# A change to a kernel

A Trainium2 kernel in raw Bass. Each change is traced through the code before it is run; then its result is given, and at the end why.

## The inputs

From the reference program:

~~~python
D_MODEL = 2048
BATCH = 1
SEQ = 256
DEPTH = 2
N_EVEN = (DEPTH + 1) // 2
N_ODD = DEPTH // 2
RMS_EPS = 1e-6
HG_HEADS = 8
HG_KDIM = 128
HG_VDIM = D_MODEL // 2 // HG_HEADS
HG_CHUNK = 64
HG_K_TOTAL = HG_HEADS * HG_KDIM
HG_V_TOTAL = HG_HEADS * HG_VDIM
SB_HEADS = 8
SB_HEAD_DIM = D_MODEL // 2 // SB_HEADS
SB_BLOCK = 128
SB_TOTAL = SB_HEADS * SB_HEAD_DIM
AB_SIZES = (HG_K_TOTAL, HG_K_TOTAL, HG_V_TOTAL, HG_V_TOTAL, SB_TOTAL, SB_TOTAL, SB_TOTAL)
AB_IN_DIM = sum(AB_SIZES)
AB_SPLITS = tuple(int(v) for v in np.cumsum(AB_SIZES)[:-1])
MIX_WIDTH = HG_V_TOTAL + SB_TOTAL
POOL_WINDOWS = (2, 4, 8, 16)
N_POOL_GROUPS = len(POOL_WINDOWS)
POOL_GROUP = D_MODEL // N_POOL_GROUPS
FFN_HIDDEN = -(-8 * D_MODEL // (3 * 256)) * 256
kernel_name = 'hgrn2_stickbreak_pool_hybrid'
_drawn_inputs = setup_inputs
def setup_inputs(seed: int = 0) -> dict:
    key = jax.random.key(seed)
    ks = jax.random.split(key, 14)
    f32 = jnp.float32
    nrm = lambda k, shape, fan_in: jax.random.normal(k, shape, f32) * (fan_in ** -0.5)
    return {
        'x': jax.random.normal(ks[0], (BATCH, SEQ, D_MODEL), f32),
        'mix_norm': 1.0 + 0.02 * jax.random.normal(ks[1], (DEPTH, D_MODEL), f32),
        'ffn_norm': 1.0 + 0.02 * jax.random.normal(ks[2], (DEPTH, D_MODEL), f32),
        'final_norm': 1.0 + 0.02 * jax.random.normal(ks[3], (D_MODEL,), f32),
        'ab_w_in': nrm(ks[4], (N_EVEN, D_MODEL, AB_IN_DIM), D_MODEL),
        'lb_logits': 0.1 * jax.random.normal(ks[5], (N_EVEN + 1, HG_K_TOTAL), f32),
        'hg_out_norm': 1.0 + 0.02 * jax.random.normal(ks[6], (N_EVEN, HG_VDIM), f32),
        'ab_w_out': nrm(ks[7], (N_EVEN, MIX_WIDTH, D_MODEL), MIX_WIDTH),
        'pool_w': nrm(ks[8], (N_ODD, N_POOL_GROUPS, POOL_GROUP, POOL_GROUP), POOL_GROUP),
        'pool_scale': 1.0 + 0.02 * jax.random.normal(ks[9], (N_ODD, D_MODEL), f32),
        'ffn_w_gate': nrm(ks[10], (DEPTH, D_MODEL, FFN_HIDDEN), D_MODEL),
        'ffn_w_up': nrm(ks[11], (DEPTH, D_MODEL, FFN_HIDDEN), D_MODEL),
        'ffn_w_down': nrm(ks[12], (DEPTH, FFN_HIDDEN, D_MODEL), FFN_HIDDEN),
    }
def setup_inputs(seed=0):
    import zlib
    import numpy as np
    out = dict(_drawn_inputs(seed))
    spreads = {}
    factors = {'mix_norm': 2.741,
     'ffn_norm': 3.272,
     'final_norm': 2.939,
     'lb_logits': 8.0,
     'hg_out_norm': 6.301,
     'pool_scale': 4.78}
    for name, (base, spread) in spreads.items():
        noise = np.random.default_rng([zlib.crc32(name.encode()), seed]).standard_normal(out[name].shape)
        drawn = base * np.exp(spread * noise) if base else spread * noise
        out[name] = __import__('jax').numpy.asarray(drawn.astype(out[name].dtype))
    for name, factor in factors.items():
        out[name] = (out[name] * factor).astype(out[name].dtype)
    return out
~~~

## The kernel

This version passes the check below. Parts that the changes do not touch are left out, as marked.

~~~python
from contextlib import ExitStack, contextmanager
from dataclasses import dataclass
import concourse.bass as bass
from concourse import mybir
F32 = mybir.dt.float32
F32R = mybir.dt.float32r
U32 = mybir.dt.uint32
ALU = mybir.AluOpType
ACT = mybir.ActivationFunctionType
AX = mybir.AxisListType
P = 128
TOKENS = 256
D = 2048
DT = D // P
FFN = 5632
HEADS = 8
PAIRS = HEADS // 2
EPS = 1e-6
RING = 4
AHEAD = 3
COLS = 256
DEPTH = 8
SLOT = DEPTH * COLS
QA, FA, IA, GA, QB, KB, VB = (1024 * n for n in range(7))
UNITS = (3, 2, 2, 2, 2)
WIDE = 512
WINDOWS = (2, 4, 8, 16)
GROUPS = len(WINDOWS)
SPILL = 16
HG_LINKS = 30
LEVELS = 7
S_V, J_V = (0, 12), (0, 5)
S_QK, J_QK = (4, 8, 16, 20), (1, 3, 6, 8)
HG_SLOTS, HG_JOBS = 8, 4
S_HG, J_HG = 24, 10
X_HG = 2 * PAIRS
S_OUTB, J_OUTB = S_HG + HG_SLOTS * PAIRS, J_HG + HG_JOBS * PAIRS
S_OUTA, J_OUTA = S_OUTB + 8, J_OUTB + 4
UNIT_ALL = sum(UNITS)
BLOCK, BLOCK_SUMS = 6, 4
FFN_SLOTS = 12 * UNIT_ALL + 6 * len(UNITS)
FFN_JOBS = 6 + 5 * len(UNITS)
S_FFN0, J_FFN0 = S_OUTA + 8, J_OUTA + 4
S_POOL, J_POOL = S_FFN0 + FFN_SLOTS, J_FFN0 + FFN_JOBS
S_FFN1, J_FFN1 = S_POOL + GROUPS, J_POOL + GROUPS
SLOTS, JOBS = S_FFN1 + FFN_SLOTS, J_FFN1 + FFN_JOBS
T_OUT, T_H0 = 0, 4
T_POOL = T_H0 + UNIT_ALL
T_MIX = T_POOL + 4
T_H1 = T_MIX + 4
T_HIDDEN = (T_H0, T_H1)
N_MIX0, N_FFN0, N_MIX1, N_FFN1, N_FINAL = range(5)
V_MIX, V_FFN, V_LB, V_HGN, V_ALL = 0, 32, 64, 80, 81
# ... lines 54 to 68 left out
    def first(self):
        return self.a == 1
    @property
    def homes(self):
        return (1, 0) if self.first else (0, 1)
    @property
    def final(self):
        return self.a + 2 == UNIT_ALL
PAIR_DOWN = ((0, 0), (1, 0), (0, 1), (1, 1), (2, 0), (2, 1), (3, 0), (3, 1))
AFTER = {4: 0, 5: 1, 6: 2}
# ... lines 79 to 95 left out
LAYERS = (ffn_groups(S_FFN0, J_FFN0, 0), ffn_groups(S_FFN1, J_FFN1, 1))
assert LAYERS[0][-1].down[-1][0] + 1 == S_POOL and LAYERS[1][-1].down[-1][0] + 1 == SLOTS
assert LAYERS[0][-1].j_down + 4 == J_POOL and LAYERS[1][-1].j_down + 4 == JOBS
BLOCK_OF = {k + i: (k, i) for groups in LAYERS for g in groups for k in g.blocks for i in range(BLOCK)}
def block_index(s0):
    return [k for groups in LAYERS for g in groups for k in g.blocks].index(s0)
def range_of(s0):
    return block_index(s0) % 2
# ... lines 104 to 108 left out
def places():
    free = [(s % RING, s + 1) for s in range(S_FFN0 - RING, S_FFN0)]
    laps, out, s = [S_FFN0 // RING] * RING, {}, S_FFN0
    def take():
        at, lo = free.pop(0)
        laps[at] += 1
        return Place(at, lo, laps[at])
    while s < SLOTS:
        if s in BLOCK_OF:
            out[s] = b11, b12, b22, b21 = [take() for _ in range(4)]
            free += [(b22.at, s + 3), (b11.at, s + (5 if range_of(s) == 0 else 4)), (b12.at, s + 5), (b21.at, s + 6)]
            s += BLOCK
        else:
            out[s] = [take()]
            free.append((out[s][0].at, s + 1))
            s += 1
    return out
PLACES = places()
SOURCE = (0, 0, 2, 0, 1, 3)
def split_at(t):
    return t % RING if t < S_FFN0 else (t - S_FFN0) % AHEAD
def split_free(t):
    return t + 1 - (AHEAD if t >= S_FFN0 + AHEAD else RING)
assert S_FFN0 % RING == 0
SUM_FOR = {1: 1, 3: 3, 4: 2, 5: 4}
STORES = ((0, 3 * WIDE, D), (2 * WIDE, 3 * WIDE, D))
class Count:
    def __init__(self, base, stride=0, i=0):
        self.base, self.stride, self.i = base, stride, i
    def __add__(self, k):
        return Count(self.base + k, self.stride, self.i)
    def times(self, k):
        return Count(self.base * k, self.stride * k, self.i)
    def lap(self):
        return Count(self.base // RING, self.stride // RING, self.i)
    @property
    def place(self):
        assert self.stride % RING == 0
        return self.base % RING
    @property
    def parity(self):
        assert self.stride % 2 == 0
        return self.base % 2
    @property
    def value(self):
        return self.base + self.i * self.stride if self.stride else self.base
def need(eng, semaphore, count):
    v = count.value if isinstance(count, Count) else count
    if not (isinstance(v, int) and v <= 0):
        eng.wait_ge(semaphore, v)
class Chain:
    def __init__(self, eng, sem):
        self.eng, self.sem, self.base, self.n, self.used = eng, sem, 0, 0, 0
    def link(self, ins):
        ins.then_inc(self.sem, 1)
        self.n += 1
    def settle(self):
        self.eng.wait_ge(self.sem, self.base + self.n)
    @contextmanager
    def loop(self, first, end, per):
        start = self.base + self.n
        with self.eng.Fori(first, end) as i:
            self.base, self.n = i * per + (start - first * per), 0
            yield i
            assert self.n == per, f"{self.n} links in a loop's body"
        self.base, self.n = start + (end - first) * per, 0
def one(tile):
    v = tile.value if isinstance(tile, Count) else tile
    return slice(v, v + 1) if isinstance(v, int) else bass.ds(v, 1)
def both(tile):
    v = tile.value
    return slice(v, v + 2) if isinstance(v, int) else bass.ds(v, 2)
def tiles_of(p):
    return both(p.times(2))
def trunk(nc, x, mix_norm, ffn_norm, final_norm, ab_w_in, lb_logits, hg_out_norm, ab_w_out,
          pool_w, pool_scale, w_gate, w_up, w_down, out):
    with ExitStack() as ctx:
        def sb(name, shape, dt=F32):
            return ctx.enter_context(nc.sbuf_tensor(name, shape, dt))
        def sem(name):
            return ctx.enter_context(nc.semaphore(name))
        def semaphores(name, n):
            return [sem(f"{name}{i}") for i in range(n)]
        raw = sb("raw", [P, RING, SLOT])
        hi = sb("hi", [P, RING, SLOT], F32R)
        lo = sb("lo", [P, RING, SLOT], F32R)
        xn = sb("xn", [P, 2, D])
        act = sb("act", [P, DT, 2, TOKENS], F32R)
        mid = sb("mid", [P, DT, 2, TOKENS], F32R)
        ident = sb("ident", [P, P])
        ones = sb("ones", [P, P])
        ones_r = sb("ones_r", [P, P], F32R)
        vecs = sb("vecs", [P, V_ALL + 1])
        eps = vecs[:, V_ALL:V_ALL + 1]
        rows_in = sb("rows_in", [P, 2 * P])
        vrows = rows_in[:, 0:P]
        squares = rows_in[:].bitcast(mybir.dt.bfloat16)
        small = sb("small", [P, 38])
        lbs = small[:, 0:16].rearrange("p (n k) -> p n k", n=2)
        norms = small[:, 16:26].rearrange("p (n h) -> p n h", n=5)
        rows = norms[:, N_MIX0, :]
        ssq = small[:, 26:34].rearrange("p (h m) -> p h m", h=2)
        z_scale = small[:, 34:38].rearrange("p (n h) -> p n h", n=2)
        work = sb("work", [P, 7376])
        rstd = work[:, 6416:6672]
        rstd2 = rstd.unsqueeze(1).to_broadcast((P, 2, TOKENS))
        cross = work[:, 5904:6416].rearrange("p (c t) -> p c t", c=2)
        tri = work[:, 6672:6928].rearrange("p (c t) -> p c t", c=2)
        lmask = work[:, 6928:7376].rearrange("p (l j) -> p l j", l=LEVELS)
        def pair(a):
            return work[:, a:a + 512].rearrange("p (c t) -> p c t", c=2)
        q, k, vT = pair(0), pair(512), pair(1024)
        values = work[:, 1024:2048].rearrange("p (h s v) -> p h s v", h=4, s=2)
        vnat = work[:, 1536:2048].rearrange("p (h s v) -> p h s v", h=2, s=2)
        att = work[:, 2048:2816].rearrange("p (h b t) -> p h b t", h=2, b=3)
        att_sb = work[:, 2048:2816].rearrange("p (h t) -> p h t", h=2)
        att_own = work[:, 2048:2560].rearrange("p (g t) -> p g t", g=4)
        att_cross = work[:, 2560:2816].rearrange("p (h t) -> p h t", h=2)
# ... lines 227 to 240 left out
        def sums_view(a):
            return a.rearrange("p (u d h t) -> p u d h t", u=2, d=4, h=2)
        mid_sums = mid[:, 8:16, :, :].rearrange("p k c t -> p (k c t)")
        sums = [[sums_view(mid_sums[:, 2048 * c:2048 * (c + 1)]) for c in range(2)],
                [sums_view(a[:, AHEAD, :]) for a in (hi, lo)]]
        def kept_view(a):
            return work[:, a:a + 1024].rearrange("p (d h t) -> p d h t", d=4, h=2)
        x_kept = [[[kept_view(3072), kept_view(4096)], [kept_view(5120), kept_view(6144)]],
                  [[kept_view(2048), kept_view(3072)], [kept_view(4096), kept_view(5120)]]]
        window = work[:, 5120:6656].rearrange("p (g t) -> p g t", g=GROUPS)
        across = work[:, 3072:5120]
        window_hi = hi[:, AHEAD, 0:GROUPS * 3 * P].rearrange("p (g t) -> p g t", g=GROUPS)
        window_lo = lo[:, AHEAD, 0:GROUPS * P].rearrange("p (g t) -> p g t", g=GROUPS)
        z_halves = [mid[:, 4 * n:4 * n + 4, :, :].rearrange("p k c t -> p (k c t)")
                    .rearrange("p (c h d) -> p c h d", c=2, h=2) for n in range(2)]
        main = ctx.enter_context(nc.psum_tensor("main", [P, 4, 512], F32))
        aux = ctx.enter_context(nc.psum_tensor("aux", [P, 4, 512], F32))
        def start_bank(n):
            tensor, at = ((aux, 0), (aux, 1), (aux, 2), (aux, 3), (main, 2), (main, 3), (aux, 0), (aux, 1))[n]
            return tensor[:, at, :].rearrange("p (c t) -> p c t", c=2)
        def bank(job):
            return main[:, 2 * job.parity:2 * job.parity + 2, :]
        bank_a, bank_b = main[:, 0:2, :], main[:, 2:4, :]
        bank_x, bank_q5, bank_q3, bank_q4 = (aux[:, n, :] for n in range(4))
        bank_q6, bank_p7 = main[:, 0, :], main[:, 1, :]
        x_loaded, raw_loaded = semaphores("x_loaded", 4), semaphores("raw_loaded", RING)
        out_scaled = semaphores("out_scaled", 5)
        last_half = sem("last_half")
        last_added = sem("last_added")
        ident_made = sem("ident_made")
        ones_made = sem("ones_made")
        pads_made = sem("pads_made")
        hi_ready = sem("hi_ready")
        cross_ready = sem("cross_ready")
        row_sq = sem("row_sq")
        row_rms = sem("row_rms")
        vec_T = sem("vec_T")
        vecs_ready = sem("vecs_ready")
        lb_diff = sem("lb_diff")
        lb_ready = sem("lb_ready")
# ... lines 281 to 333 left out
        sq_done = sem("sq_done")
        row_sum = sem("row_sum")
# ... lines 336 to 355 left out
        def _(sp):
            x_rows = x[0].rearrange("(h p) d -> p h d", p=P)
            def load_x(c):
                sp.dma_start(xn[:, :, WIDE * c:WIDE * (c + 1)], x_rows[:, :, WIDE * c:WIDE * (c + 1)]
                             ).then_inc(x_loaded[c], 16)
            def load(s, src, depth):
                need(sp, lo_ready, s + (1 - RING))
                size = depth * src.shape[-1]
                dst = raw[:, s.place, 0:size].rearrange("p (k c) -> p k c", k=depth)
                sp.dma_start(dst, src).then_inc(raw_loaded[s.place], 16)
            def block_rows(w, row, depth, col):
                return w[row:row + depth * P, bass.ds(col, COLS)].rearrange("(k p) c -> p k c", p=P)
            def wide_rows(w, row, col, depth=4):
                return w[row:row + depth * P, col:col + WIDE].rearrange("(k p) c -> p k c", p=P)
            def first_half(a):
                return raw[:, 0, 1024 * a:1024 * (a + 1)].rearrange("p (k c) -> p k c", k=2)
# ... lines 372 to 399 left out
            def place(p, src):
                sp.wait_ge(lo_ready, p.free)
                sp.dma_start(raw[:, p.at, :].rearrange("p (k c) -> p k c", k=4), src).then_inc(raw_loaded[p.at], 16)
            def gate_block(layer, g, k):
                for p, (row, u) in zip(PLACES[g.blocks[k]], ((0, 0), (0, 1), (1, 1), (1, 0))):
                    place(p, wide_rows(w_gate[layer], WIDE * (2 * k + row), WIDE * (g.a + u)))
            def unit(w, s, u):
                for k in range(4):
                    place(PLACES[s + k][0], wide_rows(w, WIDE * k, WIDE * u))
# ... lines 409 to 432 left out
            for h in range(2):
                for n in range(2):
                    a, b = STORES[h][n:n + 2]
                    sp.wait_ge(out_scaled[2 * h + n], 1)
                    sp.dma_start(out[0, h * P:(h + 1) * P, a:b], xn[:, h, a:b]).then_inc(out_stored, 16)
            sp.wait_ge(out_stored, 5 * 16)
        @block.gpsimd
# ... lines 440 to 497 left out
        def _(sc):
            def copy(out_, in_):
                return nc.scalar.copy(out_, in_)
            def split(s):
                need(sc, raw_loaded[s.place], (s.lap() + 1).times(16))
                need(sc, slot_used, s + (1 - RING))
                copy(hi[:, s.place, :], raw[:, s.place, :]).then_inc(hi_ready, 1)
            def prepare(t):
                if t in BLOCK_OF:
                    s0, i = BLOCK_OF[t]
                    p = PLACES[s0][SOURCE[i]]
                    if i in SUM_FOR:
                        sc.wait_ge(sum_made, BLOCK_SUMS * block_index(s0) + SUM_FOR[i])
                    else:
                        sc.wait_ge(raw_loaded[p.at], 16 * p.lap)
                else:
                    p = PLACES[t][0]
                    sc.wait_ge(raw_loaded[p.at], 16 * p.lap)
                sc.wait_ge(slot_used, split_free(t))
                copy(hi[:, split_at(t), :], raw[:, p.at, :]).then_inc(hi_ready, 1)
            def take_cross(s, job):
                need(sc, slot_used, s + 1)
                need(sc, job_emptied, job)
                copy(cross, bank(job)[:, :, TOKENS:]).then_inc(cross_ready, 1)
            def sigmoid(out_, in_, scale=1.0):
                return nc.scalar.activation(out_, in_, ACT.Sigmoid, scale=scale)
            def root(out_, in_, scale):
                return nc.scalar.activation(out_, in_, ACT.Sqrt, bias=eps, scale=scale)
# ... lines 526 to 534 left out
            def h_hi_of(c, tiles=range(4)):
                sc.wait_ge(x_T, c + 1)
                for d in tiles:
                    nc.scalar.mul(act[:, 4 * c + d, 0, :], start_bank(2 * c + d // 2)[:, d % 2, :],
                                  vecs[:, V_MIX + 4 * c + d:V_MIX + 4 * c + d + 1]).then_inc(h_hi, 1)
            h_hi_of(0, (0, 1))
            sc.wait_ge(raw_first, 16)
            copy(hi[:, 0, 0:1024], raw[:, 0, 0:1024]).then_inc(hi_first, 1)
            h_hi_of(0, (2, 3))
            sc.wait_ge(raw_loaded[0], 16)
            copy(hi[:, 0, 1024:], raw[:, 0, 1024:]).then_inc(hi_ready, 1)
            h_hi_of(1)
            split(Count(1))
# ... lines 548 to 554 left out
            for h in range(2):
# ... lines 556 to 558 left out
                else:
                    sc.wait_ge(row_sq, 1)
                nc.scalar.activation(junk, xn[:, h, :], ACT.Square, accum_out=rows[:, h:h + 1]).then_inc(row_sq, 1)
                split(Count(5 + h))
            sc.wait_ge(ident_made, 1)
# ... lines 564 to 612 left out
            def hg_last(p, j):
# ... lines 614 to 616 left out
                if j == 1:
                    need(sc, hg_pv, p + 1)
                    nc.scalar.activation(xl[0], aux[:, 0, :].rearrange("p (h t) -> p h t", h=2),
                                         ACT.Square).then_inc(hg_sq, 1)
                    need(sc, hg_sq, p + 1)
                    copy(mid[:, 6:8, 0, :], xl[0]).then_inc(sq_hi, 1)
# ... lines 623 to 635 left out
            def take_hi(k, dst, gain, o=None):
                sc.wait_ge(turned, k + 1)
                if gain is None:
                    o = aux[:, 2:4, :] if o is None else o
                    copy(dst, o.rearrange("p b (d t) -> p (b d) t", t=TOKENS)).then_inc(turn_hi, 1)
                    return
                for d in range(4):
                    ins = nc.scalar.mul(dst[:, d, :], aux[:, 2 + d // 2, (d % 2) * TOKENS:(d % 2 + 1) * TOKENS],
                                        vecs[:, gain + d:gain + d + 1])
                ins.then_inc(turn_hi, 1)
            def take_hidden(layer, u, u_local, o=None):
                take_hi(T_HIDDEN[layer] + u, mid[:, 4 * u_local:4 * u_local + 4, 0, :], None, o)
            def take_x(k, m, gain):
                take_hi(k, act[:, 4 * m:4 * m + 4, 0, :], gain + 4 * m)
            def square(norm, m):
                for h in range(2):
                    need(sc, sq_done, 8 * (norm - 1) + 2 * m + h)
                    nc.scalar.activation(squares, xn[:, h, WIDE * m:WIDE * (m + 1)], ACT.Square,
                                         accum_out=ssq[:, h, m:m + 1]).then_inc(sq_done, 1)
            def row_root(norm):
                sc.wait_ge(row_sum, norm)
                root(norms[:, norm, :], norms[:, norm, :], 1.0 / D).then_inc(row_rms, 1)
            def keep_x(k, m, gain, layer):
                sc.wait_ge(turned, k + 1)
                kept = x_kept[layer][m // 2][m % 2]
                for d in range(4):
                    ins = nc.scalar.mul(kept[:, d].rearrange("p h t -> p (h t)"),
                                        aux[:, 2 + d // 2, (d % 2) * TOKENS:(d % 2 + 1) * TOKENS],
                                        vecs[:, gain + 4 * m + d:gain + 4 * m + d + 1])
                ins.then_inc(x_copied, 1)
                sc.wait_ge(x_copied, 4 * layer + m + 1)
                copy(act[:, 4 * m:4 * m + 4, 0, :], kept.rearrange("p d h t -> p d (h t)")).then_inc(turn_hi, 1)
            def sums_hi(layer, k):
                sc.wait_ge(a_sums, 2 * layer + k + 1)
                for u in range(2):
                    ins = copy(sums[k][0][:, u].rearrange("p d h t -> p (d h t)"),
                               x_kept[layer][k][u].rearrange("p d h t -> p (d h t)"))
                ins.then_inc(a_hi, 1)
# ... lines 674 to 688 left out
            def squash(out_, in_, norm, h, used):
                need(sc, sig_used, used)
                sigmoid(out_, in_, norms[:, norm, h:h + 1]).then_inc(gate_sig, 1)
            def unit_out(s, bank_, norm, used):
                sc.wait_ge(slot_used, s + 1)
                for h in range(2):
                    squash(sig[:, h, :], bank_[:, h, :], norm, h, used)
            def keep_up(s, g, norm):
                sc.wait_ge(slot_used, s + 1)
                sc.wait_ge(turned, T_HIDDEN[g.layer] + g.a)
                for h in range(2):
                    ins = nc.scalar.mul(g_of[:, 0, h, :], bank_b[:, h, :], norms[:, norm, h:h + 1])
                ins.then_inc(up_kept, 1)
# ... lines 702 to 718 left out
            for layer, groups in enumerate(LAYERS):
# ... lines 720 to 734 left out
                def squash_gates(g, b):
                    used = 3 * g.pair
                    if b == 0:
                        sc.wait_ge(gate_ready, 4 * g.pair + 1)
                        squash(sig[:, 0, :], c11, norm, 0, used)
                    if b == 1:
                        sc.wait_ge(gate_ready, 4 * g.pair + 2)
                        squash(sig[:, 0, :], sig[:, 1, :], norm, 1, used + 1)
                    if b == 2:
                        for h in range(2):
                            sc.wait_ge(gate_ready, 4 * g.pair + 3 + h)
                            squash(sig[:, h, :], g_of[:, 1, h, :], norm, h, used + 2)
                for g in groups:
# ... lines 748 to 756 left out
                    for i in range(BLOCK):
                        prepare(g.blocks[0] + i + AHEAD)
                        if g.first and i == 2:
                            take_hidden(layer, g.a - 1, 0, bank_b)
                    for b in range(4):
                        s = g.ups[0] + b
# ... lines 763 to 778 left out
                    for s, _ in g.early:
                        prepare(s + AHEAD)
                    for n, (s, m, i) in enumerate(g.down):
                        if s + AHEAD < SLOTS:
                            prepare(s + AHEAD)
                        if n == 0:
                            take_hidden(layer, g.a + 1, g.homes[1])
                        if g.final and layer == 0 and n in AFTER:
                            take_x(T_POOL + AFTER[n], AFTER[n], V_MIX + DT)
                        if g.final and layer == 0 and n == 6:
                            sc.wait_ge(windows_made, 2 * GROUPS)
                            copy(window_hi, window).then_inc(window_split, 1)
                        if g.final and i == 1 and not (layer == 1 and m == 3):
                            sc.wait_ge(job_emptied, g.j_down + m + 1)
                            square((N_MIX1, N_FINAL)[layer], m)
            for h in range(2):
                sc.wait_ge(last_added, h + 1)
                sc.wait_ge(sq_done, 8 * (N_FINAL - 1) + 6 + h)
                nc.scalar.activation(squares, xn[:, h, 3 * WIDE:], ACT.Square,
                                     accum_out=ssq[:, h, 3:4]).then_inc(sq_done, 1)
                sc.wait_ge(row_sum, N_FINAL + h)
                root(norms[:, N_FINAL, h:h + 1], norms[:, N_FINAL, h:h + 1], 1.0 / D).then_inc(row_rms, 1)
            sc.wait_ge(row_rstd, N_FINAL + 2)
            sc.wait_ge(x_gained, 3)
            nc.scalar.mul(xn[:, 1, 0:2 * WIDE], xn[:, 1, 0:2 * WIDE],
                          norms[:, N_FINAL, 1:2]).then_inc(out_scaled[4], 1)
            sc.wait_ge(out_scaled[4], 1)
            sc.dma_start(out[0, P:2 * P, 0:2 * WIDE], xn[:, 1, 0:2 * WIDE]).then_inc(out_stored, 16)
        @block.vector
        def _(ve):
            V = nc.vector
            chain = Chain(ve, dve_chain)
            def mul(out_, a, b):
                return V.tensor_tensor(out_, a, b, ALU.mult)
            def split(s):
                need(ve, hi_ready, s + 1)
                V.tensor_tensor(lo[:, s.place, :], raw[:, s.place, :], hi[:, s.place, :].bitcast(F32),
                                ALU.subtract).then_inc(lo_ready, 1)
            def prepare(t):
                ve.wait_ge(hi_ready, t + 1)
                s0, i = BLOCK_OF.get(t, (t, 0))
                at = [p.at for p in PLACES[s0]]
                src = raw[:, at[SOURCE[i]], :]
                V.tensor_tensor(lo[:, split_at(t), :], src, hi[:, split_at(t), :].bitcast(F32), ALU.subtract
                                ).then_inc(lo_ready, 1)
                if t not in BLOCK_OF:
                    return
                def add(a, b):
                    V.tensor_tensor(raw[:, at[a], :], raw[:, at[a], :], raw[:, at[b], :], ALU.add
                                    ).then_inc(sum_made, 1)
                def loaded(n):
                    ve.wait_ge(raw_loaded[at[n]], 16 * PLACES[s0][n].lap)
                if i == 0:
                    loaded(1)
                    add(0, 1)
                    loaded(2)
                    add(1, 2)
                if i == 1:
                    add(0, 2)
                if i == (3 if range_of(s0) == 0 else 2):
                    loaded(3)
                    ve.wait_ge(sum_made, BLOCK_SUMS * block_index(s0) + 3)
                    add(3, 0)
            def empty(out_, s, job, crosses):
                need(ve, cross_ready, crosses + 1)
                V.tensor_tensor(out_, bank(job)[:, :, 0:TOKENS], cross, ALU.add).then_inc(job_emptied, 1)
            def divide(a, job):
                need(ve, job_emptied, job + 1)
                mul(a, a, rstd2).then_inc(divided, 1)
            def add_residual(s, bank_, m):
                need(ve, slot_used, s + 1)
                xs = xn[:, :, WIDE * m:WIDE * (m + 1)]
                V.tensor_tensor(xs, xs, bank_, ALU.add).then_inc(job_emptied, 1)
            def h_lo(c, tiles=range(4)):
                for d in tiles:
                    ve.wait_ge(h_hi, 4 * c + 2 * (d // 2) + 2)
                    V.scalar_tensor_tensor(act[:, 4 * c + d, 1, :], start_bank(2 * c + d // 2)[:, d % 2, :],
                                           vecs[:, V_MIX + 4 * c + d:V_MIX + 4 * c + d + 1],
                                           act[:, 4 * c + d, 0, :].bitcast(F32), ALU.mult, ALU.subtract
                                           ).then_inc(h_ready, 1)
# ... lines 859 to 904 left out
            def keep_values(dst, s, job, width):
                need(ve, slot_used, s + 1)
                for n in range(2):
                    ins = V.tensor_scalar(dst[:, :, n, :],
                                          bank(job)[:, n, 0:width].rearrange("p (h v) -> p h v", v=P),
                                          rows[:, n:n + 1], None, ALU.mult)
                    if n == 0:
                        chain.link(ins)
                ins.then_inc(job_emptied, 1)
# ... lines 914 to 942 left out
            def halves(a, lv):
                return a.rearrange("p h (n two j) -> p (h n) two j", two=2, j=1 << lv)
            def level(p, lv):
                h, n = 1 << lv, TOKENS >> lv
                X, Q, K, A, B = (halves(a, lv) for a in (xl[lv % 2], q, k, pre, suf))
# ... lines 948 to 959 left out
            def keep_level(lv):
                h = 1 << lv
                o = att_own.rearrange("p g (n two j) -> p g n two j", two=2, j=h)[:, :, :, 1, :]
                m = lmask[:, lv:lv + 1, :].rearrange("p a (n j) -> p a n j", j=h).to_broadcast((P, 4, 64 // h, h))
                d = aux[:, 1 + lv % 2, 0:4 * 64].rearrange("p (g n j) -> p g n j", g=4, j=h)
                V.copy_predicated(o, m.bitcast(U32), d).then_inc(level_kept, 1)
            def hg_own(p, j):
                s, job = p.times(HG_SLOTS) + (S_HG + j), p.times(HG_JOBS) + (J_HG + j // 2)
                if j == 1:
# ... lines 969 to 979 left out
                    chain.settle()
                    V.tensor_scalar(k, pre, -1.0, 1.0, ALU.mult, ALU.add).then_inc(f_ready, 1)
                elif j == 3:
                    empty(xl[1], s, job, p.times(3) + (X_HG + 1))
# ... lines 984 to 1073 left out
            def take_hidden(layer, u, u_local, o=None):
                take_lo(T_HIDDEN[layer] + u, mid[:, 4 * u_local:4 * u_local + 4, :, :], None, o)
            def take_x(k, m, gain):
                take_lo(k, act[:, 4 * m:4 * m + 4, :, :], gain + 4 * m)
            def sum_rows(norm):
                ve.wait_ge(sq_done, 8 * norm)
                V.tensor_reduce(norms[:, norm, :], ssq[:], AX.X, ALU.add).then_inc(row_sum, 1)
            def invert(norm):
                ve.wait_ge(row_rms, norm + 1)
                V.reciprocal(norms[:, norm, :], norms[:, norm, :]).then_inc(row_rstd, 1)
            def keep_x(k, m, layer):
                ve.wait_ge(turn_hi, k + 1)
                kept = x_kept[layer][m // 2][m % 2]
                V.tensor_tensor(act[:, 4 * m:4 * m + 4, 1, :], kept.rearrange("p d h t -> p d (h t)"),
                                act[:, 4 * m:4 * m + 4, 0, :].bitcast(F32), ALU.subtract).then_inc(turn_taken, 1)
            def sums_of(layer, k):
                (a11, a21), (a12, a22) = [[x_kept[layer][k][u][:, :, h, :] for h in range(2)] for u in range(2)]
                def minus(out_, a, b):
                    return V.tensor_tensor(out_, a, b, ALU.subtract)
                ve.wait_ge(turn_taken, (T_OUT, T_MIX)[layer] + 2 * k + 2)
                chain.link(minus(a22, a21, a22))
                chain.settle()
                chain.link(minus(a21, a11, a21))
                chain.settle()
                chain.link(minus(a11, a11, a22))
                chain.settle()
                minus(a12, a12, a11).then_inc(a_sums, 1)
            def sums_lo(layer, k):
                ve.wait_ge(a_hi, 2 * layer + k + 1)
                for u in range(2):
                    hi_, lo_ = (sums[k][c][:, u].rearrange("p d h t -> p (d h t)") for c in range(2))
                    ins = V.tensor_tensor(lo_, x_kept[layer][k][u].rearrange("p d h t -> p (d h t)"),
                                          hi_.bitcast(F32), ALU.subtract)
                    if u == 0:
                        chain.link(ins)
                ins.then_inc(a_ready, 1)
            def scaled(out_, in_, norm, h, by):
                return V.scalar_tensor_tensor(out_, in_, norms[:, norm, h:h + 1], by, ALU.mult, ALU.mult)
            def gate_out(layer, u, slot_of, norm, k):
                ve.wait_ge(turned, k)
                for h in range(2):
                    ve.wait_ge(gate_sig, 2 * (UNIT_ALL * layer + u) + h + 1)
                    ins = scaled(g_of[:, slot_of, h, :], bank_a[:, h, :], norm, h, sig[:, h, :])
                    if h == 0:
                        chain.link(ins)
                ins.then_inc(job_emptied, 1)
            def up_out(s, slot_of, norm):
                need(ve, slot_used, s + 1)
                chain.settle()
                for h in range(2):
                    ins = scaled(g_of[:, slot_of, h, :], bank_b[:, h, :], norm, h, g_of[:, slot_of, h, :])
                    if h == 0:
                        chain.link(ins)
                ins.then_inc(job_emptied, 1)
            def keep_z(g):
                s = Count(S_POOL + g)
                need(ve, slot_used, s + 1)
                need(ve, mix_done, g - 1)
                for h in range(2):
                    ins = V.scalar_tensor_tensor(zt[g % 2][:, h, :], (bank_a, bank_b)[g % 2][:, h, :],
                                                 norms[:, N_MIX1, h:h + 1], across[:, WIDE * g:WIDE * (g + 1)],
                                                 ALU.mult, ALU.mult)
                    if h == 0:
                        chain.link(ins)
                ins.then_inc(job_emptied, 1)
            def split_z(g):
                ve.wait_ge(z_hi, g + 1)
                Z = z_halves[g % 2]
                V.tensor_tensor(Z[:, 1], zt[g % 2], Z[:, 0].bitcast(F32), ALU.subtract).then_inc(z_lo, 1)
            def mix_in(g):
                ve.wait_ge(mix_done, g + 1)
                xs = xn[:, :, WIDE * g:WIDE * (g + 1)]
                V.tensor_tensor(xs, xs, aux[:, 0:2, :], ALU.add).then_inc(x_mixed, 1)
            for j in range(8):
                if j == 0:
# ... lines 1149 to 1168 left out
            def start_of_layer(layer, b, norm):
# ... lines 1170 to 1174 left out
                else:
                    if b == 0:
                        keep_x(T_MIX + 2, 2, 1)
                        mix_in(GROUPS - 1)
                    if b == 1:
                        keep_x(T_MIX + 3, 3, 1)
# ... lines 1181 to 1183 left out
                        sums_of(1, 0)
                    if b == 1:
                        sums_lo(1, 0)
                if b == 1 + layer:
                    sums_of(layer, 1)
                if b == 2 + layer:
                    sums_lo(layer, 1)
            for layer, groups in enumerate(LAYERS):
                norm = (N_FFN0, N_FFN1)[layer]
                if layer == 1:
                    ve.wait_ge(scale_loaded, 16)
                    for g in range(GROUPS):
                        if g > 0:
                            keep_z(g)
                            prepare(S_POOL + g + AHEAD)
                            split_z(g)
                            if g > 1:
                                keep_x(T_MIX + g - 2, g - 2, 1)
                            mix_in(g - 1)
                        else:
                            sum_rows(N_MIX1)
                            invert(N_MIX1)
                            ve.wait_ge(row_rstd, N_MIX1 + 1)
                            keep_z(g)
                            prepare(S_POOL + g + AHEAD)
                            split_z(g)
                            take_x(T_POOL + 3, 3, V_MIX + DT)
                def combine(g, b):
                    c21, e = sig[:, 1, :], g_of[:, 1, 1, :]
                    u0 = 2 * (UNIT_ALL * layer + g.a)
                    if b == 0:
                        ve.wait_ge(slot_used, g.x + 2)
                        V.tensor_tensor(c11, bank_x, c11, ALU.add).then_inc(gate_ready, 1)
                        chain.settle()
                        V.tensor_tensor(c21, bank_q4, e, ALU.subtract).then_inc(gate_ready, 1)
                        V.tensor_tensor(g_of[:, 1, 0, :], g_of[:, 1, 0, :], bank_q3, ALU.add).then_inc(gate_ready, 1)
                        V.tensor_tensor(e, bank_q5, e, ALU.add).then_inc(gate_ready, 1)
                        ve.wait_ge(gate_sig, u0 + 1)
                        scaled(sig[:, 0, :], c11, norm, 0, sig[:, 0, :]).then_inc(gates_out, 1)
# ... lines 1223 to 1237 left out
                for g in groups:
# ... lines 1239 to 1266 left out
                    for b in range(4):
# ... lines 1268 to 1273 left out
                        if b == 2:
                            take_hidden(layer, g.a, g.homes[0])
                    for m, (s, _) in enumerate(g.early):
                        add_residual(Count(s), (bank_a, bank_b)[m % 2], m)
                        prepare(s + AHEAD)
                    for n, (s, m, i) in enumerate(g.down):
                        if i == 1 and s + 1 < SLOTS:
                            add_residual(Count(s), (bank_a, bank_b)[m % 2], m)
                        if s + AHEAD < SLOTS:
                            prepare(s + AHEAD)
# ... lines 1284 to 1290 left out
                                            ALU.subtract).then_inc(window_split, 1)
                        if g.final and layer == 1 and n in AFTER:
                            m = AFTER[n] + 1
                            ve.wait_ge(final_loaded, 16)
                            ve.wait_ge(sq_done, 8 * (N_FINAL - 1) + 2 * m)
                            for h in range(2):
                                xs = xn[:, h, WIDE * (m - 1):WIDE * m]
                                ins = mul(xs, xs, across[:, WIDE * (m - 1):WIDE * m])
                                if h == 0:
                                    chain.link(ins)
                            ins.then_inc(x_gained, 1)
            ve.wait_ge(x_gained, 3)
            for h in range(2):
                row = norms[:, N_FINAL, h:h + 1]
                xs = xn[:, h, 3 * WIDE:]
                ve.wait_ge(last_half, h + 1)
                ins = V.tensor_tensor(xs, xs, bank_b[:, h, :], ALU.add)
                ins.then_inc(last_added, 1)
                ve.wait_ge(sq_done, 8 * (N_FINAL - 1) + 7 + h)
                V.tensor_reduce(row, ssq[:, h:h + 1, :], AX.X, ALU.add).then_inc(row_sum, 1)
                ve.wait_ge(row_rms, N_FINAL + 1 + h)
                V.reciprocal(row, row).then_inc(row_rstd, 1)
                ve.wait_ge(row_rstd, N_FINAL + 1 + h)
                chain.settle()
                a, b = STORES[h][0:2]
                V.tensor_scalar(xn[:, h, a:b], xn[:, h, a:b], row, None, ALU.mult).then_inc(out_scaled[2 * h], 1)
                V.scalar_tensor_tensor(xs, xs, row, across[:, 3 * WIDE:],
                                       ALU.mult, ALU.mult).then_inc(out_scaled[2 * h + 1], 1)
        @block.tensor
        def _(pe):
            mm = nc.tensor.matmul
            def slot(s, job, rhs, k0, depth, first, last):
                if first:
                    need(pe, job_emptied, job + (-1))
                need(pe, lo_ready, s + 1)
                for c in range(2):
                    for n in range(depth):
                        at = n * COLS + c * P
                        mm(bank(job)[:, c, :], hi[:, s.place, at:at + P], rhs[:, k0 + n, :, :],
                           start=(first and n == 0), stop=False)
                        ins = mm(bank(job)[:, c, TOKENS:], lo[:, s.place, at:at + P], rhs[:, k0 + n, 0, :],
                                 start=False, stop=(last and n == depth - 1))
                ins.then_inc(slot_used, 1)
            def turn(out_, in_):
                return nc.tensor.transpose(out_, in_, ident[:])
            def turn_x(c):
                pe.wait_ge(x_loaded[c], 16)
                for d in range(4):
                    for h in range(2):
                        ins = turn(start_bank(2 * c + d // 2)[:, d % 2, h * P:(h + 1) * P],
                                   xn[:, h, (4 * c + d) * P:(4 * c + d + 1) * P])
                ins.then_inc(x_T, 1)
            def weigh(o, v0, v1, a00, a01, a11):
                mm(o[:, 0:P], v0, a00, start=True, stop=False)
                mm(o[:, P:2 * P], v0, a01, start=False, stop=False)
                return mm(o[:, P:2 * P], v1, a11, start=False, stop=True)
            def sb_after(s):
# ... lines 1348 to 1386 left out
            def wide_job(s, job, lhs, k0, first, last):
                if first:
                    need(pe, job_emptied, job - 1)
                wide(s, bank(Count(job)), lhs, k0, first, last)
            def product(s, o, a, first, last):
                pe.wait_ge(hi_ready, s + 1)
                at = split_at(s)
                for c in range(2):
                    for n in range(4):
                        mm(o, a[c][:, n, :], hi[:, at, n * WIDE:(n + 1) * WIDE],
                           start=(first and c == 0 and n == 0), stop=False)
                pe.wait_ge(lo_ready, s + 1)
                for n in range(4):
                    ins = mm(o, a[0][:, n, :], lo[:, at, n * WIDE:(n + 1) * WIDE], start=False,
                             stop=(last and n == 3))
                ins.then_inc(slot_used, 1)
            def first_part(tiles, w, c):
                for n in tiles:
                    for h in range(2):
                        ins = mm(bank_a[:, h, :], act[:, n, c, h * P:(h + 1) * P], w[:, 0, n * WIDE:(n + 1) * WIDE],
                                 start=(n == 0 and c == 0 and w is hi), stop=False)
                return ins
# ... lines 1409 to 1430 left out
            for v in range(2):
                for c in range(4):
                    s = S_V[v] + c
                    if s == 0:
# ... lines 1435 to 1450 left out
                        pe.wait_ge(lo_ready, 1)
                        first_part((2, 3), lo, 0).then_inc(slot_used, 1)
                        pe.wait_ge(vecs_ready, 2)
                        turn_x(2)
# ... lines 1455 to 1470 left out
            def level(p, lv):
# ... lines 1472 to 1475 left out
                X = xl[lv % 2]
# ... lines 1477 to 1538 left out
            def turn_wide(k, src, o=None):
                need(pe, turn_taken, k)
                for d in range(4):
                    for h in range(2):
                        at = (d % 2) * TOKENS + h * P
                        ins = turn((aux[:, 2:4, :] if o is None else o)[:, d // 2, at:at + P],
                                   src[:, h, d * P:(d + 1) * P])
                ins.then_inc(turned, 1)
            def turn_hidden(layer, u, slot_of, o=None):
                turn_wide(T_HIDDEN[layer] + u, g_of[:, slot_of], o)
            def turn_xn(k, m):
                turn_wide(k, xn[:, :, WIDE * m:WIDE * (m + 1)])
            def mix(g):
# ... lines 1552 to 1555 left out
                Z = z_halves[g % 2]
# ... lines 1557 to 1572 left out
            def a_tiles(r, h):
                return [act[:, 4 * r:4 * r + 4, c, h * P:(h + 1) * P] for c in range(2)]
            def sum_tiles(k, u, h):
                return [sums[k][c][:, u, :, h, :] for c in range(2)]
            def gate_block(g, k):
                s, start, end = g.blocks[k], k == 0, k == 1
                product(s, bank_x, a_tiles(2 * k, 0), start, end)
                product(s + 1, bank_q5, sum_tiles(k, 1, 1), start, end)
                product(s + 2, bank_q3, sum_tiles(k, 1, 0), start, end)
                if k == 0 and g.first:
                    pe.wait_ge(job_emptied, g.job + 2)
                    turn_hidden(g.layer, g.a - 1, 1, bank_b)
                product(s + 3, bank_q6, sum_tiles(k, 0, 0), start, end)
                product(s + 4, bank_p7, sum_tiles(k, 0, 1), start, end)
                product(s + 5, bank_q4, a_tiles(2 * k + 1, 1), start, end)
            def start_of_layer(layer, b):
                if layer == 0 and b == 0:
                    pe.wait_ge(job_emptied, J_FFN0)
                    turn_xn(T_OUT + 3, 3)
                if layer == 1 and b == 0:
                    pe.wait_ge(x_mixed, GROUPS - 1)
                    turn_xn(T_MIX + 2, 2)
                    mix(GROUPS - 1)
                if layer == 1 and b == 1:
                    pe.wait_ge(x_mixed, GROUPS)
                    turn_xn(T_MIX + 3, 3)
            for layer, groups in enumerate(LAYERS):
# ... lines 1600 to 1612 left out
                for g in groups:
# ... lines 1614 to 1631 left out
                    for b in range(4):
                        wide(g.ups[0] + b, bank_b, act, 4 * b, b == 0, b == 3)
                    pe.wait_ge(a_ready, 2 * layer + 2)
                    gate_block(g, 1)
# ... lines 1636 to 1641 left out
                    for b in range(4):
                        wide(g.ups[1] + b, bank_b, act, 4 * b, b == 0, b == 3)
                        if b == 2:
                            pe.wait_ge(sig_used, 3 * g.pair + 2)
                            turn_hidden(layer, g.a, 0)
                    for m, (s, job) in enumerate(g.early):
                        if m == 0:
                            pe.wait_ge(gate_ready, 4 * g.pair + 2)
                        else:
                            pe.wait_ge(job_emptied, job - 1)
                        wide(s, (bank_a, bank_b)[m % 2], mid, 0, True, True)
                    for n, (s, m, i) in enumerate(g.down):
                        if s + 2 >= SLOTS:
                            continue
                        pe.wait_ge(turn_taken, T_HIDDEN[layer] + g.a + i + 1)
                        if i == 0:
                            pe.wait_ge(job_emptied, g.j_down + m - 1)
                        wide(s, (bank_a, bank_b)[m % 2], mid, 4 * g.homes[i], i == 0, i == 1)
                        if n == 0:
                            pe.wait_ge(job_emptied, g.j_down)
                            turn_hidden(layer, g.a + 1, 1)
                        if g.final and layer == 0 and n in AFTER:
                            pe.wait_ge(job_emptied, g.j_down + AFTER[n] + 1)
                            turn_xn(T_POOL + AFTER[n], AFTER[n])
            final = LAYERS[1][-1]
            pe.wait_ge(job_emptied, JOBS - 2)
            for h in range(2):
                for s, m, i in final.down[-2:]:
                    at = split_at(s)
                    pe.wait_ge(hi_ready, s + 1)
                    pe.wait_ge(lo_ready, s + 1)
                    for n in range(4):
                        w_hi, w_lo = (a[:, at, n * WIDE:(n + 1) * WIDE] for a in (hi, lo))
                        t_hi, t_lo = (mid[:, 4 * i + n, c, h * P:(h + 1) * P] for c in range(2))
                        mm(bank_b[:, h, :], t_hi, w_hi, start=(i == 0 and n == 0), stop=False)
                        mm(bank_b[:, h, :], t_lo, w_hi, start=False, stop=False)
                        ins = mm(bank_b[:, h, :], t_hi, w_lo, start=False, stop=(i == 1 and n == 3))
                ins.then_inc(last_half, 1)
_INS = ["x", "mix_norm", "ffn_norm", "final_norm", "ab_w_in", "lb_logits", "hg_out_norm", "ab_w_out",
        "pool_w", "pool_scale", "ffn_w_gate", "ffn_w_up", "ffn_w_down"]
def kernel(**inputs):
    import numpy as np
    from concourse import bacc
    from concourse.bass_utils import run_bass_kernel_spmd
    nc = bacc.Bacc("TRN2", target_bir_lowering=False, num_devices=1)
    arrays, args = {}, []
    for name in _INS:
        a = np.ascontiguousarray(inputs[name])
        arrays[f"in_{name}"] = a
        args.append(nc.dram_tensor(f"in_{name}", a.shape, mybir.dt.from_np(a.dtype), kind="ExternalInput").ap())
    args.append(nc.dram_tensor("out_0", (1, TOKENS, D), F32, kind="ExternalOutput").ap())
    trunk(nc, *args)
    return run_bass_kernel_spmd(nc, [arrays], core_ids=[0]).results[0]["out_0"]
~~~

## The check

Each version is built for the chip and then run in the instruction-level simulator with its race detector on. The run must end, and the outputs must be finite and agree with the reference within bounds. A version can fail by a data race, a semaphore race, a deadlock, NaN or inf, wrong values, a read of memory that it has not written, or a refusal by the build. The simulator fills memory that was never written with NaN and refuses most reads of bytes that still belong to an earlier tile.

## Change 1, to the kernel above

~~~diff
--- before.py
+++ after.py
@@ -131,6 +131,7 @@
     return t + 1 - (AHEAD if t >= S_FFN0 + AHEAD else RING)
 assert S_FFN0 % RING == 0
 SUM_FOR = {1: 1, 3: 3, 4: 2, 5: 4}
+LAST = ((0, 3 * WIDE, D), (1, 3 * WIDE, 3 * WIDE + COLS), (1, 3 * WIDE + COLS, D))
 STORES = ((0, 3 * WIDE, D), (2 * WIDE, 3 * WIDE, D))
 class Count:
     def __init__(self, base, stride=0, i=0):
@@ -208,6 +209,7 @@
         norms = small[:, 16:26].rearrange("p (n h) -> p n h", n=5)
         rows = norms[:, N_MIX0, :]
         ssq = small[:, 26:34].rearrange("p (h m) -> p h m", h=2)
+        last_ssq = [ssq[:, 0, :], small[:, 30:35]]
         z_scale = small[:, 34:38].rearrange("p (n h) -> p n h", n=2)
         work = sb("work", [P, 7376])
         rstd = work[:, 6416:6672]
@@ -262,6 +264,7 @@
             return main[:, 2 * job.parity:2 * job.parity + 2, :]
         bank_a, bank_b = main[:, 0:2, :], main[:, 2:4, :]
         bank_x, bank_q5, bank_q3, bank_q4 = (aux[:, n, :] for n in range(4))
+        last_banks = (bank_b[:, 0, :], bank_b[:, 1, 0:COLS], aux[:, 0, 0:COLS])
         bank_q6, bank_p7 = main[:, 0, :], main[:, 1, :]
         x_loaded, raw_loaded = semaphores("x_loaded", 4), semaphores("raw_loaded", RING)
         out_scaled = semaphores("out_scaled", 5)
@@ -791,11 +794,13 @@
                         if g.final and i == 1 and not (layer == 1 and m == 3):
                             sc.wait_ge(job_emptied, g.j_down + m + 1)
                             square((N_MIX1, N_FINAL)[layer], m)
-            for h in range(2):
-                sc.wait_ge(last_added, h + 1)
-                sc.wait_ge(sq_done, 8 * (N_FINAL - 1) + 6 + h)
-                nc.scalar.activation(squares, xn[:, h, 3 * WIDE:], ACT.Square,
-                                     accum_out=ssq[:, h, 3:4]).then_inc(sq_done, 1)
+            for n, (h, a, b) in enumerate(LAST):
+                sc.wait_ge(last_added, n + 1)
+                sc.wait_ge(sq_done, 8 * (N_FINAL - 1) + 6 + n)
+                nc.scalar.activation(squares[:, 0:b - a], xn[:, h, a:b], ACT.Square,
+                                     accum_out=last_ssq[h][:, 3 + n // 2:4 + n // 2]).then_inc(sq_done, 1)
+                if n == 1:
+                    continue
                 sc.wait_ge(row_sum, N_FINAL + h)
                 root(norms[:, N_FINAL, h:h + 1], norms[:, N_FINAL, h:h + 1], 1.0 / D).then_inc(row_rms, 1)
             sc.wait_ge(row_rstd, N_FINAL + 2)
@@ -1196,10 +1201,10 @@
                         if g > 0:
                             keep_z(g)
                             prepare(S_POOL + g + AHEAD)
+                            mix_in(g - 1)
                             split_z(g)
                             if g > 1:
                                 keep_x(T_MIX + g - 2, g - 2, 1)
-                            mix_in(g - 1)
                         else:
                             sum_rows(N_MIX1)
                             invert(N_MIX1)
@@ -1303,11 +1308,13 @@
             for h in range(2):
                 row = norms[:, N_FINAL, h:h + 1]
                 xs = xn[:, h, 3 * WIDE:]
-                ve.wait_ge(last_half, h + 1)
-                ins = V.tensor_tensor(xs, xs, bank_b[:, h, :], ALU.add)
-                ins.then_inc(last_added, 1)
-                ve.wait_ge(sq_done, 8 * (N_FINAL - 1) + 7 + h)
-                V.tensor_reduce(row, ssq[:, h:h + 1, :], AX.X, ALU.add).then_inc(row_sum, 1)
+                for n, (half, a, b) in enumerate(LAST):
+                    if half == h:
+                        ve.wait_ge(last_half, n + 1)
+                        V.tensor_tensor(xn[:, h, a:b], xn[:, h, a:b], last_banks[n],
+                                        ALU.add).then_inc(last_added, 1)
+                ve.wait_ge(sq_done, 8 * (N_FINAL - 1) + 7 + 2 * h)
+                V.tensor_reduce(row, last_ssq[h], AX.X, ALU.add).then_inc(row_sum, 1)
                 ve.wait_ge(row_rms, N_FINAL + 1 + h)
                 V.reciprocal(row, row).then_inc(row_rstd, 1)
                 ve.wait_ge(row_rstd, N_FINAL + 1 + h)
@@ -1665,17 +1672,18 @@
                             turn_xn(T_POOL + AFTER[n], AFTER[n])
             final = LAYERS[1][-1]
             pe.wait_ge(job_emptied, JOBS - 2)
-            for h in range(2):
+            for o, (h, a, b) in zip(last_banks, LAST):
+                a, b = a - 3 * WIDE, b - 3 * WIDE
                 for s, m, i in final.down[-2:]:
                     at = split_at(s)
                     pe.wait_ge(hi_ready, s + 1)
                     pe.wait_ge(lo_ready, s + 1)
                     for n in range(4):
-                        w_hi, w_lo = (a[:, at, n * WIDE:(n + 1) * WIDE] for a in (hi, lo))
+                        w_hi, w_lo = (w[:, at, n * WIDE + a:n * WIDE + b] for w in (hi, lo))
                         t_hi, t_lo = (mid[:, 4 * i + n, c, h * P:(h + 1) * P] for c in range(2))
-                        mm(bank_b[:, h, :], t_hi, w_hi, start=(i == 0 and n == 0), stop=False)
-                        mm(bank_b[:, h, :], t_lo, w_hi, start=False, stop=False)
-                        ins = mm(bank_b[:, h, :], t_hi, w_lo, start=False, stop=(i == 1 and n == 3))
+                        mm(o, t_hi, w_hi, start=(i == 0 and n == 0), stop=False)
+                        mm(o, t_lo, w_hi, start=False, stop=False)
+                        ins = mm(o, t_hi, w_lo, start=False, stop=(i == 1 and n == 3))
                 ins.then_inc(last_half, 1)
 _INS = ["x", "mix_norm", "ffn_norm", "final_norm", "ab_w_in", "lb_logits", "hg_out_norm", "ab_w_out",
         "pool_w", "pool_scale", "ffn_w_gate", "ffn_w_up", "ffn_w_down"]
~~~

### Trace

1. The hunks, in order.
- `LAST`: three pieces (h, a, b) = (0,1536,2048), (1,1536,1792), (1,1792,2048).
- `last_ssq`: `ssq[:, 0, :]` = `small[:, 26:30]`, and `small[:, 30:35]`, whose last column 34 is also the first column of `z_scale = small[:, 34:38]`.
- `last_banks`: `main` bank 2, `main` bank 3 columns 0:256, `aux` bank 0 columns 0:256.
- ScalarE tail: three Squares instead of two; `last_added`, `sq_done`, `row_sum`, `row_rms`.
- VectorE pool loop: `mix_in(g - 1)` moves ahead of `split_z(g)` and `keep_x`; `mix_done`, `z_hi`, `z_lo`, `x_mixed`, `turn_hi`, `turn_taken`.
- VectorE tail: three adds, new `sq_done` target, reduce over `last_ssq[h]`.
- TensorE tail: three groups into `last_banks`, weight columns a:b, three increments of `last_half`.

2. TensorE tail. After subtracting 3·WIDE = 1536, (a, b) = (0,512), (0,256), (256,512). Weight slices for n = 3 of piece 2 are `3*512+256 : 3*512+512` = 1792:2048, inside SLOT = 2048. The stationary `t_hi` is [128,128], the moving operand [128,256], the output 256 fp32 columns within one bank. Each piece opens with `start=(i == 0 and n == 0)` in a bank of its own, so no start clears the written bits of another open group. The comprehension variable is renamed to `w`, so `a` keeps the column offset. Float32r operands and fp32 PSUM output are the types already declared.

3. PSUM collisions in the tail. The Trainium skill page "PSUM — Partial Sum Buffer" states that two engines on one bank and quadrant collide even at disjoint columns, and that matmuls complete in program order. VectorE reads bank 2 after `last_half >= 1` while TensorE writes `main` bank 3; it reads `main` bank 3 after `last_half >= 2` while TensorE writes `aux` bank 0; it reads `aux` bank 0 after `last_half >= 3`, when TensorE has finished. Three distinct banks keep the pairs apart.

4. Are earlier readers of `aux` bank 0 done before piece 2 writes it? That bank is `bank_x`, read in `combine` at b == 0: `V.tensor_tensor(c11, bank_x, c11, ALU.add).then_inc(gate_ready, 1)`, then `chain.settle()`. VectorE later runs `add_residual` for the final group's down jobs, and TensorE waits `pe.wait_ge(job_emptied, JOBS - 2)` ahead of the tail. For the final group `j_down + 4 == JOBS`, so JOBS − 2 is met by the residual add of m = 1, issued on the FIFO VectorE queue well after `combine`. The hidden tiles that the down matmuls need come from `turn_hidden`, after `sig_used` and `job_emptied` waits that follow from the gate results built on `c11`. The earlier readers `mix_in`, `hg_last`, `h_hi_of` and `h_lo` lie before layer 1's gate blocks, which already write this bank with `product(s, bank_x, ...)`. Other readers may sit in the omitted parts of `combine`.

5. Counting `sq_done` with N_FINAL = 4: base 8·3 = 24. `square(N_FINAL, m)` runs for m = 0, 1, 2 and lifts the count to 30. Tail n = 0 waits 30, makes 31; n = 1 waits 31, makes 32; n = 2 waits 32, makes 33. Each Square waits for the previous one, which orders the rewrites of `squares`. VectorE waits 24+7+0 = 31 for h = 0 and 24+7+2 = 33 for h = 1. Both equal the last Square of their half. The increments come from one engine in a chain, so each value has a single meaning.

6. Interleaving, by hand. VectorE h = 0: add (`last_added` 1), ScalarE Square n = 0, reduce (`row_sum` reaches 4; `sum_rows` for norms 1..3 gave 3), root waits N_FINAL + 0 = 4, `row_rms` reaches 5, reciprocal waits 5. VectorE h = 1: adds make `last_added` 2 and 3; ScalarE n = 1 squares and `continue`s, n = 2 squares, reduce makes `row_sum` 5, root waits 4 + 1 = 5, `row_rms` 6 meets `N_FINAL + 1 + h` = 6. ScalarE at n = 1 waits on an add that VectorE issues after its h = 0 reciprocal, which needs only the n = 0 root, already issued. No cycle arises.

7. Accumulator targets: n = 0 writes column 3 of `last_ssq[0]` = small 29; n = 1 writes column 3 of `last_ssq[1]` = small 33; n = 2 writes column 4 = small 34. The h = 1 reduce reads 30:35: columns 30, 31, 32 from `square(N_FINAL, 0..2)` at h = 1, and 33, 34 from the tail. The sum covers 3·512 + 256 + 256 = 2048 elements, matching `1.0 / D`. The reduce input becomes [P,4] or [P,5] into a [P,1] row along AX.X, a free-dimension reduction in SBUF. `squares` is [P,512] bf16, and `squares[:, 0:256]` matches `xn[:, 1, a:b]`.

8. Does column 34 still belong to `z_scale`? No printed line uses `z_scale`: `keep_z` takes `norms[:, N_MIX1, h:h + 1]` instead. Any use would be in omitted lines, which are not guessed at. Column 34 is written at n = 2 before the reduce reads it, guarded by `sq_done >= 33`. Whether `accum_out` overwrites or adds to old contents, the Trainium skill does not say; columns 26:34 are rewritten for every norm after the first and reduced directly, which only gives right norms if it overwrites, so stale column 34 does not enter the sum. The write comes after `last_added >= 3`, at the end of every engine's chain.

9. Final scaling. ScalarE's multiply of `xn[:, 1, 0:1024]` waits `row_rstd >= 6`; VectorE's `scalar_tensor_tensor` on `xs` follows `row_rstd`, hence the Squares that read `xs`, hence both adds. The split adds write disjoint columns 1536:1792 and 1792:2048.

10. Moved `mix_in(g - 1)`. It now waits `mix_done >= g` before `split_z(g)` raises `z_lo` and before `keep_x(T_MIX + g - 2)` raises `turn_taken`. A deadlock needs `mix(g - 1)` on TensorE to depend on either. `mix(g - 1)` reads `z_halves[(g - 1) % 2]`, split in trip g − 1. The printed last trip shows TensorE running `turn_xn(T_MIX + 2, 2)` then `mix(3)`; `turn_wide` needs `turn_taken >= T_MIX + 2`, raised by `keep_x(T_MIX + 1)` in trip 3, while VectorE's `mix_in(3)` stays in `start_of_layer`. In trip 3, `mix_in(2)` needs `mix(2)`; if preceded by `turn_xn(T_MIX + 1)`, that needs `keep_x(T_MIX)` from trip 2 and `x_mixed >= 2` from trip 2, both earlier. Trip 2 likewise needs `take_x(T_POOL + 3)` from trip 0. The bodies of `mix` and the TensorE and ScalarE pool loops are left out. Neighbours: `mix_in` touches `xn` group g − 1 and `aux` banks 0:2; `split_z` and `keep_x` touch `zt`, `mid`, `work`, `act`, so no data edge is lost. `x_mixed` only rises earlier.

11. Forecast. No fault is found on the printed lines. The riskiest new access is the matmul group into `aux[:, 0, 0:COLS]`, closed by `pe.wait_ge(job_emptied, JOBS - 2)` and, for its reader, `ve.wait_ge(last_half, n + 1)`. Remaining risks lie in omitted code: a deadlock from the moved `mix_in`, then an unordered use of `z_scale` column 34. The version is expected to pass.

Verdict before the run: it passes the check (chance of passing: 80 in 100).

### Result

The version passed the check. It also gave the right result on a Trainium2 chip.

## Why change 1 passed

A near version failed with a data race:

~~~text
PsumBankConflict: PSUM bank conflict (core 0): DVE READ(main) and the earlier PE WRITE(main) both use PSUM bank 3, partitions 0-31, and nothing orders them: the earlier instruction is PE instruction #9042 and engine DVE is only synchronized with PE instructions through #9018.
Prior Instruction I-14352 :  PE Matmult out=[dt.float32@main_set+1792:[[2048, 128], [1, 256]]] in=[dt.float32r@lo_set+1792:[[8192, 128], [1, 256]], dt.float32r@mid_set+3712:[[8192, 128], [1, 128]]] start_tensor_calc=False stop_tensor_calc=True tile_size=(128, 128) tile_position=(0, 0)  update:S[last_half]++1
[cut]
~~~

From that version to this one:

~~~diff
--- before.py
+++ after.py
@@ -265,4 +265,5 @@
         bank_a, bank_b = main[:, 0:2, :], main[:, 2:4, :]
         bank_x, bank_q5, bank_q3, bank_q4 = (aux[:, n, :] for n in range(4))
+        last_banks = (bank_b[:, 0, :], bank_b[:, 1, 0:COLS], aux[:, 0, 0:COLS])
         bank_q6, bank_p7 = main[:, 0, :], main[:, 1, :]
         x_loaded, raw_loaded = semaphores("x_loaded", 4), semaphores("raw_loaded", RING)
@@ -1311,5 +1312,5 @@
                     if half == h:
                         ve.wait_ge(last_half, n + 1)
-                        V.tensor_tensor(xn[:, h, a:b], xn[:, h, a:b], bank_b[:, h, a - 3 * WIDE:b - 3 * WIDE],
+                        V.tensor_tensor(xn[:, h, a:b], xn[:, h, a:b], last_banks[n],
                                         ALU.add).then_inc(last_added, 1)
                 ve.wait_ge(sq_done, 8 * (N_FINAL - 1) + 7 + 2 * h)
@@ -1672,5 +1673,5 @@
             final = LAYERS[1][-1]
             pe.wait_ge(job_emptied, JOBS - 2)
-            for h, a, b in LAST:
+            for o, (h, a, b) in zip(last_banks, LAST):
                 a, b = a - 3 * WIDE, b - 3 * WIDE
                 for s, m, i in final.down[-2:]:
@@ -1681,7 +1682,7 @@
                         w_hi, w_lo = (w[:, at, n * WIDE + a:n * WIDE + b] for w in (hi, lo))
                         t_hi, t_lo = (mid[:, 4 * i + n, c, h * P:(h + 1) * P] for c in range(2))
-                        mm(bank_b[:, h, a:b], t_hi, w_hi, start=(i == 0 and n == 0), stop=False)
-                        mm(bank_b[:, h, a:b], t_lo, w_hi, start=False, stop=False)
-                        ins = mm(bank_b[:, h, a:b], t_hi, w_lo, start=False, stop=(i == 1 and n == 3))
+                        mm(o, t_hi, w_hi, start=(i == 0 and n == 0), stop=False)
+                        mm(o, t_lo, w_hi, start=False, stop=False)
+                        ins = mm(o, t_hi, w_lo, start=False, stop=(i == 1 and n == 3))
                 ins.then_inc(last_half, 1)
 _INS = ["x", "mix_norm", "ffn_norm", "final_norm", "ab_w_in", "lb_logits", "hg_out_norm", "ab_w_out",
~~~

The most fragile place is the split of the second half's last output tile into two 256-column pieces. The rule is in the Trainium skill page "PSUM — Partial Sum Buffer": a TensorE write and a VectorE read on one bank and quadrant collide even at disjoint columns, so PSUM is guarded by bank, not by address.

In the near version both pieces went to `bank_b[:, h, a:b]` with h = 1, which is `main` bank 3. VectorE's add for piece 1 waits only `ve.wait_ge(last_half, n + 1)` = 2 and reads columns 0:256, while TensorE goes on with piece 2 into columns 256:512. The message matches: bank 3, and I-14352 writes `main_set+1792` = 3·512 + 256, 256 wide, from `lo_set+1792` = 3·512 + 256, with `stop_tensor_calc=True` and `last_half++1`: piece 2's last matmul. The read is likely piece 1's add; the message is cut before it. Message and skill page agree.

`last_banks` sends piece 2 to `aux[:, 0, 0:COLS]`, so the pieces use `main` bank 2, `main` bank 3 and `aux` bank 0, and each read follows its own bank's last write. In the kernel before the change, bank 3 held one group and `last_half >= 2` covered all of it. The near version on a chip: not run.

The trace in hindsight. Step 3 decided it: three distinct banks, each read after its own `last_half` count, under the bank-and-quadrant rule that the near version broke. Step 4 rested on left-out parts of `combine` and `ffn_groups`, step 8 on unseen uses of `z_scale` and on inferring that `accum_out` overwrites, step 10 on the unseen `mix` and a guessed order in TensorE's pool loop. The run settles that the moved `mix_in(g - 1)` does not deadlock, that the checker finds no unordered access to small column 34 or `aux` bank 0, and that the five-column reduce gives the right norm; the chip run also gave right values.

To carry over. When a matmul output is split into column pieces so that VectorE can read one piece while TensorE computes the next, map each piece to its PSUM bank and check that the piece being read shares no bank and quadrant with the piece being written; disjoint columns do not separate them.
